# A change to a kernel

A Trainium2 kernel in raw Bass. Each change is traced through the code before it is run; then its result is given, and at the end why.

## The inputs

From the reference program:

~~~python
D_MODEL = 1024
BATCH = 1
SEQ = 256
DEPTH = 1
N_META = 16
GDN_HEADS = 8
GDN_DK = 128
GDN_DV = 128
CONV_WIDTH = 4
CHUNK = 64
ATT_HEADS = 8
ATT_KV_HEADS = 2
ATT_HD = 128
ATT_GROUP = ATT_HEADS // ATT_KV_HEADS
IDX_HEADS = 8
IDX_HD = 64
TOPK_MAX = 256
Q_BLOCK = 128
ROPE_THETA = 10000.0
D_FF = 4 * D_MODEL
EPS = 1e-6
GDN_QK_W = GDN_HEADS * GDN_DK
GDN_V_W = GDN_HEADS * GDN_DV
ATT_Q_W = ATT_HEADS * ATT_HD
ATT_KV_W = ATT_KV_HEADS * ATT_HD
SPLITS = (GDN_QK_W, GDN_QK_W, GDN_V_W, GDN_V_W, GDN_HEADS, GDN_HEADS,
          ATT_Q_W, ATT_KV_W, ATT_KV_W, IDX_HEADS * IDX_HD, IDX_HD, IDX_HEADS,
          D_MODEL, D_MODEL)
N_IN = sum(SPLITS)
DEPTH_2 = 2
N_A_LAYERS = DEPTH_2 // 2
N_B_LAYERS = DEPTH_2 - N_A_LAYERS
RET_HEADS = 4
RET_QK_DIM = D_MODEL // RET_HEADS
RET_V_DIM = 2 * RET_QK_DIM
RET_CHUNK = 128
DIFF_HEAD_DIM = 64
DIFF_HEADS = D_MODEL // (2 * DIFF_HEAD_DIM)
D_FF_2 = ((8 * D_MODEL // 3 + 127) // 128) * 128
CONV_WIDTH_2 = 3
ROPE_BASE = 10000.0
def setup_inputs(seed=0):
    out = dict(first_inputs(seed))
    for name, value in second_inputs(seed + 1).items():
        if name != "x":
            out[name + "_2"] = value
    return out
def setup_inputs(seed=0):
    import zlib
    import numpy as np
    out = dict(_drawn_inputs(seed))
    spreads = {}
    factors = {'post_mlp_norm': 2.693,
     'a_norm_post_2': 4.49,
     'kv_norm_2': 5.011,
     'b_norm_pre_2': 7.735,
     'b_norm_post_2': 63.671,
     'b_subln_2': 58.531,
     'ffn_norm_pre_2': 2.99,
     'ffn_norm_post_2': 4.402,
     'ffn_conv_b_2': 3.004}
    for name, (base, spread) in spreads.items():
        noise = np.random.default_rng([zlib.crc32(name.encode()), seed]).standard_normal(out[name].shape)
        drawn = base * np.exp(spread * noise) if base else spread * noise
        out[name] = __import__('jax').numpy.asarray(drawn.astype(out[name].dtype))
    for name, factor in factors.items():
        out[name] = (out[name] * factor).astype(out[name].dtype)
    return out
~~~

## The kernel

This version passes the check below. Parts that the changes do not touch are left out, as marked.

~~~python
import math
from contextlib import ExitStack
import numpy as np
import concourse.bass as bass
from concourse import mybir
F32 = mybir.dt.float32
F32R = mybir.dt.float32r
ALU = mybir.AluOpType
ACT = mybir.ActivationFunctionType
AX = mybir.AxisListType
P = 128
D = 1024
KT = D // P
NCOL = 256
META = 16
QLO = META - 4
SEQ = 256
T1 = META + SEQ
# ... lines 19 to 29 left out
STREAM = [("small", 1), ("qkv", 12), ("iq", 2), ("av", 1), ("ak", 1), ("aq", 4), ("gb", 4), ("z", 4),
# ... lines 31 to 42 left out
          ("alog", 8), ("dtb", 8), ("lam", 256)]
PCOL = {}
_at = 0
for _name, _count in PARAMS:
    PCOL[_name] = _at
# ... lines 48 to 55 stand in the diff
for _name, _count in CONST1:
    CCOL[_name] = _at
    _at += _count
NC1 = _at
_at = 0
for _name, _count in CONST2:
    CCOL[_name] = _at
    _at += _count
NC2 = _at
# ... lines 65 to 72 stand in the diff
             ("gate", 1), ("hi", 1), ("lo", 1), ("product", 1), ("squares", 1), ("root", 0), ("finish", 0),
             ("gate", 2), ("turn", 0), ("low", 0), ("hi", 2), ("lo", 2),
             ("gate", 3), ("finish", 1), ("hi", 3), ("lo", 3), ("product", 2), ("squares", 2),
             ("gate", 4), ("turn", 1), ("low", 1), ("hi", 4), ("lo", 4),
             ("gate", 5), ("hi", 5), ("lo", 5), ("product", 3), ("squares", 3), ("root", 2), ("finish", 2),
             ("gate", 6), ("turn", 2), ("low", 2), ("hi", 6), ("lo", 6), ("gate", 7), ("finish", 3), ("hi", 7), ("lo", 7)]
DIFF = [("dv", 0), ("dv", 1), ("dk", 0), ("dq", 0), ("dk", 1), ("dq", 1), ("dk", 2), ("dq", 2), ("dk", 3), ("dq", 3),
        ("dv", 2), ("dv", 3)]
STEP_SLOTS = ("iq", "av", "ak", "aq")
GATE_SLOTS = [(name, j) for name in ("gb", "z", "ga") for j in range(4)]
CHUNKS = [(META, P), (META + P, P), (0, META)]
# ... lines 84 to 86 left out
    def link(self, ins):
        ins.then_inc(self.sem, 1)
        self.n = self.n + 1
        self.eng.wait_ge(self.sem, self.n)
def slots(eng, name, step, body=4, chain=None, links=0, lead=0):
# ... lines 92 to 96 left out
        before = chain.n if chain else 0
# ... lines 98 to 106 left out
def program(nc, stream, params, const1, const2, x_in, x_tok, gains, y_out):
    ctx = ExitStack()
    with ctx:
# ... lines 110 to 112 left out
        def at(name, off, shape, dt=F32):
            return nc.alloc_sbuf_tensor_at(name, shape, dt, offset=base + off)
# ... lines 115 to 130 left out
        bcg = nxt("bcg", [P, 2, 17])
# ... lines 132 to 151 left out
        knorm, kroot, kgain, kgrow = (par[:, spare + 17 * n:spare + 17 * n + 17] for n in range(4))
        kmeta = par[0:META, spare + 68:spare + 76]
# ... lines 154 to 159 left out
        B = HB + 8704
# ... lines 161 to 163 left out
        aq = at("aq", B + 43520, [P, 8, SEQ])
        ak = at("ak", B + 51712, [P, 2, T1])
        av = at("av", B + 53888, [P, 3, NCOL])
        iq = at("iq", B + 56960, [P, 4, SEQ])
        ik = at("ik", B + 61056, [P, T1])
        ctmp = at("ctmp", B + 62144, [P, 2, 2, T1])
        lms = (at("lm", B + 62144, [P, 8, T1]), at("lm_b", HB, [P, 8, T1]))
        ibs = (at("ibias", B + 70848, [P, T1]), at("ibias_b", B + 112640, [P, T1]))
# ... lines 172 to 177 stand in the diff
        shi = at("shi", B + 43520, [P, 8, SEQ], F32R)
        slo = at("slo", B + 51712, [P, 8, SEQ], F32R)
        m1 = at("m1", B + 92672, [P, 8, SEQ])
        yo = at("yo", B + 101376, [P, 8, SEQ])
# ... lines 182 to 191 left out
        DEAD = PC + 4 * CCOL["cosa"]
# ... lines 193 to 207 left out
        on = at("on", B + 109568, [P, 2, 8, P])
# ... lines 209 to 266 left out
        AUX = [ctx.enter_context(nc.psum_tensor(f"aux{n}", [P, 512], F32)) for n in range(4)]
        def sem(name):
            return ctx.enter_context(nc.semaphore(name))
# ... lines 270 to 288 left out
        def S(name):
            if name not in named:
                named[name] = sem(name)
            return named[name]
        filled = [0] * 4
        USE = {}
        def use(bank, *names):
            for name in names:
                filled[bank] += 1
                USE[name] = (bank, filled[bank])
        def fill(name):
            bank, n = USE[name]
            if n > 1:
                nc.tensor.wait_ge(aux_free[bank], n - 1)
            return AUX[bank]
        def is_full(ins, name):
            ins.then_inc(aux_full[USE[name][0]], 1)
        def full(eng, name):
            bank, n = USE[name]
            eng.wait_ge(aux_full[bank], n)
            return AUX[bank]
        def is_free(ins, name):
            ins.then_inc(aux_free[USE[name][0]], 1)
# ... lines 312 to 315 left out
        def cst(name, rows=P, t=c1, lo=0, n=None):
            a = CCOL[name] + lo
            width = dict(CONST1 + CONST2)[name] - lo if n is None else n
            return t[0:rows, a:a + width]
        ident = cst("ident")
        use(2, "norm_mix")
        use(3, "small_t")
        turn_at = [0]
        def use_next(*names):
# ... lines 325 to 341 stand in the diff
            for hh in range(H1):
                use(hh % 2, f"tr{t}_{hh}")
                if hh % 4 == 3:
                    use(2 + hh // 4, f"pv{t}_{hh // 4}")
# ... lines 346 to 358 left out
        def use_pair(bank, name):
            for g in range(2):
                use(bank + g, f"{name}_{g}")
        for bank, name in ((0, "vt0_0"), (1, "kt0_0"), (2, "vt1_0"), (3, "kt1_0"), (0, "vt1_1"), (1, "kt1_1"),
                           (2, "gb0_0"), (3, "gb1_0"), (0, "gb1_1"), (1, "kk0_0"), (2, "kk1_0"), (3, "qk1_0"),
                           (0, "kk1_1"), (1, "qk1_1")):
            use(bank, name)
        for k in range(3):
            use(k, f"spread1_{k}")
        use_pair(2, "first_x1")
        use_pair(0, "x1_4")
        use(0, "v0_0")
# ... lines 371 to 403 left out
        for hh in range(4):
            use(hh, f"rs{hh}")
        for hh in range(4):
# ... lines 407 to 444 left out
        def mm3(out, s0, kt, cols, hi, lo, start, stop, swap=False):
# ... lines 446 to 453 left out
        def feature_slot(s0, pair, hi, lo, ready=None, t0=0):
# ... lines 455 to 482 left out
        def token_slot(s0, out, hi, lo, cols, m, t0):
            for kt in range(KT):
                ins = mm3(out, s0, kt, cols, hi[:, kt, t0:t0 + m], lo[:, kt, t0:t0 + m], kt == 0, kt == KT - 1,
                          swap=True)
# ... lines 487 to 499 left out
        pair_first = {}
# ... lines 501 to 516 left out
        def pe_layer(name, hi, lo, body=4, lead=0, ready=None, pre=None):
# ... lines 518 to 533 left out
            def step(s0, it, j):
# ... lines 535 to 543 left out
                else:
                    feature_slot(s0, u0 % 2, hi, lo, ready=ready if j == 0 else None,
                                 t0=QLO if name == "qkv" and j < 4 else 0).then_inc(slot_done, 1)
# ... lines 547 to 555 left out
        def pe_post_layer(pe, name, hi, lo, ready, kts, count, behind=None, pre=None):
# ... lines 557 to 590 left out
        def turn(pre, kt, c):
# ... lines 592 to 626 left out
        def bc(a, n):
            return a.unsqueeze(1).to_broadcast([a.shape[0], n, a.shape[1]])
# ... lines 629 to 635 left out
        def pair_done(eng, u):
            eng.wait_ge(pair_free[u % 2], u // 2 + 1)
# ... lines 638 to 678 left out
        def pool_body(pool, own):
            pool.wait_ge(S("rope"), 6)
            pool_low(pool, FIRST["gb"], FIRST["gb"] + 1)
            pool.wait_ge(S("rope"), 9)
# ... lines 683 to 766 left out
        def act_layer_out(act, own, name, pre=None):
# ... lines 768 to 796 left out
        def act_body(act, own):
# ... lines 798 to 813 left out
            def conv(s0, it, j):
# ... lines 815 to 818 left out
                for t in range(2):
                    col = (2 * j + t) * 4 + 3 + it * 32
                    t0 = QLO if j < 4 else 0
# ... lines 822 to 826 left out
                nc.scalar.activation(qkv[:, bass.ds(2 * j + 8 * it, 2), t0:T1], ctmp[:, u0 % 2, :, t0:T1], ACT.Silu)\
# ... lines 828 to 848 left out
        def act_attend(act, own):
# ... lines 850 to 852 left out
            is_free(nc.scalar.copy(small[0:META, 2, :], b[0:META, 64:88]), "small_t")
            def squares(w, dst, t0):
                nc.scalar.activation(dst[:, :, t0:T1], qkv[:, 8 * w:8 * w + 8, t0:T1], ACT.Square).then_inc(S("l2sq"), 1)
            squares(1, sqk, 0)
            def decay():
                after(act, "small_t")
                nc.scalar.activation(bg[:, :, 0:8], small[:, :, 0:8], ACT.Sigmoid)
                nc.scalar.activation(aexp[:], pcol("alog", 0, 8), ACT.Exp)
                act.wait_ge(S("g_arg"), 1)
# ... lines 862 to 867 stand in the diff
                if name == "av":
# ... lines 869 to 877 stand in the diff
                W = META + P + t * P
                for hh in range(4 * half, 4 * half + 4):
                    b = full(act, f"idx{t}_{hh}")
                    n = t * H1 + hh
                    if n >= 4:
                        act.wait_ge(S("relu_used"), n - 3)
                    is_free(nc.scalar.activation(irelu[:, hh % 4, 0:W], b[:, 0:W], ACT.Relu), f"idx{t}_{hh}")
            for step in PROJECT:
                if step[0] == "idx":
                    relus(step[1], step[2])
                    if step[2] == 0:
                        load_hi(FIRST[("av", "ak")[step[1]]] + 3, 0)
                elif step[0] == "avt":
                    act.wait_ge(S("pad"), 1)
                    b = full(act, "avt0")
# ... lines 893 to 905 stand in the diff
                    if step == ("iq", 1):
                        decay()
            gates = {"gb": gbs, "z": zs, "ga": gas}
            def gate_out(n, func=ACT.Copy):
                name, j = GATE_SLOTS[n]
                dst = gates[name]
                s, u = FIRST[name] + j, pair_first[name] + j
                act.wait_ge(slot_done, s + 1)
                nc.scalar.activation(dst[:, 2 * j:2 * j + 2], PS[u % 2][:, :, META:T1], func)\
                    .then_inc(pair_free[u % 2], 1)
                load_hi(s + 3, 0)
            def exponentials(t):
                W = META + P + t * P
# ... lines 919 to 925 left out
            after(act, "cum")
# ... lines 927 to 989 left out
        def turned_used(eng, t, hh):
            if hh >= 2 or t:
                t0, done = (t, hh - 2) if hh >= 2 else (t - 1, hh + 6)
                if done % 4 == 3:
                    full(eng, f"pv{t0}_{done // 4}")
                else:
                    eng.wait_ge(S("pv_mm"), pv_count(t0, done))
# ... lines 997 to 1005 left out
        def act_gdn(act, own):
# ... lines 1007 to 1040 left out
            nc.scalar.activation(gas[:, 6:8], PS[u % 2][:, :, META:T1], ACT.Sigmoid).then_inc(pair_free[u % 2], 1)
# ... lines 1042 to 1072 left out
            nc.scalar.activation(gss[:], gss[:], ACT.Sqrt, scale=1.0 / P).then_inc(S("ngroot"), 1)
# ... lines 1074 to 1080 left out
        def act_second(act, own):
# ... lines 1082 to 1138 left out
            def exponentials(n):
                for t in (1, 0):
                    W = P + t * P
# ... lines 1142 to 1264 left out
        def dve_layer_out(dve, own, name, pre=None):
# ... lines 1266 to 1269 left out
            def residual(c, lo, hi):
                nc.vector.scalar_tensor_tensor(ht[:, c, lo:hi], yt[:, c, lo:hi], rc[:, c:c + 1], ht[:, c, lo:hi],
                                               ALU.mult, ALU.add).then_inc(S("h_" + tag), 1)
# ... lines 1273 to 1363 left out
        def dve_body(dve, own):
# ... lines 1365 to 1367 left out
            pair_done(dve, 0)
# ... lines 1369 to 1371 left out
            def conv(s0, it, j):
                u0 = pair_first["qkv"] + j
                dve.wait_ge(S("conv_tap"), j + 1 + 4 * it)
                t0 = QLO if j < 4 else 0
                for tap in (2, 1, 0):
                    sh = 3 - tap
                    for t in range(2):
                        col = (2 * j + t) * 4 + tap + it * 32
                        ins = nc.vector.scalar_tensor_tensor(
                            ctmp[:, u0 % 2, t, t0 + sh:T1], PS[u0 % 2][:, t, t0:T1 - sh], pdyn("conv", col),
                            ctmp[:, u0 % 2, t, t0 + sh:T1], ALU.mult, ALU.add)
# ... lines 1383 to 1386 left out
            slots(dve, "qkv", conv, chain=own, links=2, lead=4)
            dve.wait_ge(c1_in, 16)
            dve.wait_ge(S("conv_silu"), 12)
            todo = list(rotations())
# ... lines 1391 to 1396 stand in the diff
                after(dve, name)
                own.link(nc.vector.tensor_tensor(x, x, bc(cst(c, lo=t0, n=W), n), ALU.mult))
                nc.vector.tensor_tensor(x, x, ctmp[:, 0, 0:n, 0:W], ALU.add).then_inc(S("rope"), 1)
                dve.wait_ge(S("rope"), step + 1)
            def scores(t, half):
                W = META + P + t * P
                for hh in range(4 * half, 4 * half + 4):
                    after(dve, f"idx{t}_{hh}")
# ... lines 1405 to 1408 left out
                    if hh == 0:
                        ins = nc.vector.scalar_tensor_tensor(iscore[:, 0:W], irelu[:, hh % 4, 0:W], w,
                                                             cst("past", lo=t * T1, n=W), ALU.mult, ALU.add)
                    else:
                        ins = nc.vector.scalar_tensor_tensor(iscore[:, 0:W], irelu[:, hh % 4, 0:W], w, iscore[:, 0:W],
                                                             ALU.mult, ALU.add)
                    ins.then_inc(S("relu_used"), 1)
            def top_bias(t, between=None):
                W = META + P + t * P
                past = cst("past", lo=t * T1, n=W)
                ibias = ibs[t]
                dve.wait_ge(S("relu_used"), t * H1 + H1)
                for n in range(ROUNDS):
                    if between and n == ROUNDS - 1:
                        between()
                    own.link(nc.vector.max(top8[:], iscore[:, 0:W]))
                    own.link(nc.vector.match_replace(iscore[:, 0:W], top8[:], iscore[:, 0:W], TAKEN))
                own.link(nc.vector.scalar_tensor_tensor(ibias[:, 0:W], iscore[:, 0:W], TAKEN, eps[:, 2:3].to_broadcast([P, W]),
                                                        ALU.is_equal, ALU.mult))
                own.link(nc.vector.scalar_tensor_tensor(ibias[:, 0:W], ibias[:, 0:W], -BIG, past, ALU.add, ALU.add))
            def decay_argument():
                after(dve, "small_t")
                nc.vector.tensor_tensor(gtmp[:, 0], small[:, :, 8:16], bc(pcol("dtb", 0, 8), 3), ALU.add)\
# ... lines 1432 to 1440 left out
            def decay_meta():
                b = full(dve, "sel")
                is_free(nc.vector.tensor_tensor(gtmp[:, 1], wide(b[:, 0:24], 8), bc(cst("head"), 3), ALU.mult), "sel")
                after(dve, "sel")
                nc.vector.tensor_reduce(bcg[:, :, 16:17], gtmp[:, 1, 0:2], AX.X, ALU.add)
                nc.vector.tensor_reduce(knorm[:, 16:17].unsqueeze(2), gtmp[:, 1, 2:3], AX.X, ALU.add).then_inc(S("bcg"), 1)
                dve.wait_ge(S("bcg"), 1)
                own.link(nc.vector.reciprocal(kgain, knorm))
                nc.vector.tensor_tensor(kgain, kgain, bcg[:, 0], ALU.mult).then_inc(S("kgain"), 1)
            def key_norms():
                b = full(dve, "l2t")
                nc.vector.tensor_scalar(kmeta, b[0:META, 40:48], EPS, None, ALU.add)
                nc.vector.tensor_scalar(gqn[:], wide(b[:, 0:32], 16)[:, :, 0:8], EPS, P * P * EPS, ALU.add, ALU.mult)
                is_free(nc.vector.tensor_scalar(knorm[:, 0:16].rearrange("p (c n) -> p c n", n=8),
                                                wide(b[:, 0:32], 16)[:, :, 8:16], EPS, None, ALU.add), "l2t")
            def decay_sums():
                b = full(dve, "cum")
# ... lines 1458 to 1460 left out
                is_free(nc.vector.tensor_tensor(ktsc[:, 8:9], b[:, 28:29], gcum[:, 16:17], ALU.subtract), "cum")
# ... lines 1462 to 1465 left out
            for step in PROJECT:
                if step == ("iq", 0):
                    load_lo(FIRST["ak"], 0)
                elif step[0] == "rot":
# ... lines 1470 to 1472 left out
                elif step[0] == "idx":
                    scores(step[1], step[2])
                elif step[0] == "l2t":
                    key_norms()
# ... lines 1477 to 1483 stand in the diff
            for t in range(2):
                W = META + P + t * P
                lm = lms[t]
                for hh in range(H1):
                    b = full(dve, f"log{t}_{hh}")
                    is_free(nc.vector.scalar_tensor_tensor(lm[:, hh, 0:W], b[:, 0:W], ATT_SCALE, ibs[t][:, 0:W],
                                                           ALU.mult, ALU.add), f"log{t}_{hh}")
# ... lines 1491 to 1494 left out
            for t in range(2):
                W = META + P + t * P
# ... lines 1497 to 1505 left out
            for t in range(2):
                for hh in range(1, H1, 2):
# ... lines 1508 to 1514 left out
                    is_free(nc.vector.tensor_copy(pT[0:META, 1, 2], b[0:META, 2 * P:3 * P]), f"tr{t}_{hh}")
            after(dve, "pv1_1")
            nc.vector.tensor_copy(mkv[:, 0].rearrange("p (h c) -> p h c", c=META), qkv[:, 8:16, 0:META])
            nc.vector.tensor_copy(mkv[:, 1].rearrange("p (h c) -> p h c", c=META), qkv[:, 16:24, 0:META])\
# ... lines 1519 to 1524 left out
            for j in range(4):
# ... lines 1526 to 1531 left out
                nc.vector.tensor_tensor(merged[:, a], merged[:, a], m1[:, a], ALU.add).then_inc(S("merged"), 1)
# ... lines 1533 to 1555 left out
        def dve_gdn(dve, own):
# ... lines 1557 to 1563 left out
            def tokens(s, g):
                b = full(dve, f"kt{s}_{g}")
                dst = ktok if s else kt0
# ... lines 1567 to 1606 left out
                        ins = nc.vector.tensor_tensor(als[a][:, w], ats[a][:, w], bc(cst("levels", n=P), w.stop - w.start),
                                                      ALU.mult)
# ... lines 1609 to 1683 left out
            levels = lambda n: cst("levels", lo=(n - FIRST_LEVEL + 1) * P, n=P)
# ... lines 1685 to 1766 left out
            nc.vector.tensor_tensor(gss[:], gss[:], gqn[:], ALU.add).then_inc(S("ngsum"), 1)
            dve.wait_ge(S("ngroot"), 1)
            own.link(nc.vector.reciprocal(gss[:], gss[:]))
            for g in range(2):
                a = slice(4 * g, 4 * g + 4)
                for s, src in ((1, on[:, 0, a]), (2, wide(AUX[USE[f"o2_{g}"][0]][:], P))):
                    r = gss[:, s - 1, a].unsqueeze(2).to_broadcast([P, 4, P])
                    ins = nc.vector.tensor_tensor(on[:, s - 1, a], src, r, ALU.mult)
# ... lines 1775 to 1790 left out
        def low_after(j):
            load_lo(FIRST["wbd"] + j + 3, 0)
        def rotations():
            yield "rot_ik", ik[:].unsqueeze(1), T1, "cosi", "sini", 0
# ... lines 1795 to 1803 stand in the diff
            after(dve, "rstd_ret")
            nc.vector.tensor_tensor(rcs[:, 0], cst("rcos", t=c2), rstd[:, 0:SEQ], ALU.mult)
            own.link(nc.vector.tensor_tensor(rcs[:, 1], cst("rsin", t=c2), rstd[:, 0:SEQ], ALU.mult))
            cos, sin = rcs[:, 0], rcs[:, 1]
            for name, dst in (("rq", rq), ("rk", rk)):
                for j in range(4):
# ... lines 1810 to 1812 left out
                    nc.vector.tensor_tensor(rt1[:], x, bc(cos, 2), ALU.mult)
                    nc.vector.tensor_tensor(rt2[:], x, bc(sin, 2), ALU.mult).then_inc(pair_free[u % 2], 1)
                    pair_done(dve, u)
                    nc.vector.tensor_tensor(dst[:, 2 * j], rt1[:, 0], rt2[:, 1], ALU.subtract)
                    own.link(nc.vector.tensor_tensor(dst[:, 2 * j + 1], rt1[:, 1], rt2[:, 0], ALU.add))
# ... lines 1818 to 1820 left out
            for hh in range(4):
                b = full(dve, f"rs{hh}")
                dec = cst("decay", t=c2, lo=hh * SEQ, n=SEQ)
                nc.vector.tensor_tensor(rp[:, hh, 0:SEQ], b[:, 0:SEQ], dec, ALU.mult)
                is_free(nc.vector.tensor_tensor(rp[:, hh, SEQ:384], b[:, SEQ:384], dec[:, 0:P], ALU.mult), f"rs{hh}")
            def finish(hh):
# ... lines 1827 to 1830 left out
                for j in (2 * hh, 2 * hh + 1):
                    pair_done(dve, pair_first["rg"] + j)
# ... lines 1833 to 1855 left out
            def project(name, j):
                dst = dk if name == "dk" else dq
# ... lines 1858 to 1862 left out
            def masked(n):
                for t in (1, 0):
                    W = P + t * P
                    past = cst("past2", t=c2, lo=t * SEQ, n=W)
# ... lines 1867 to 1876 left out
            def difference(n, between=()):
# ... lines 1878 to 1881 left out
                for t in range(2):
                    W = P + t * P
# ... lines 1884 to 1889 left out
                for hh in (2 * n, 2 * n + 1):
                    for t in range(2):
                        W = P + t * P
# ... lines 1893 to 1917 left out
            nc.vector.tensor_reduce(lamt[:, 0:2].unsqueeze(2), am[:, 0:2, 0:64], AX.X, ALU.add).then_inc(S("lam"), 1)
# ... lines 1919 to 1997 left out
        def pe_body(pe):
# ... lines 1999 to 2006 left out
            for c, (t0, m) in enumerate(CHUNKS):
                ins = nc.tensor.transpose(b[0:m, 32 * c:32 * c + 24], smf[0:24, t0:t0 + m], ident[0:24, 0:24])
            is_full(ins, "small_t")
            todo = list(rotations())
            def project(name, j):
# ... lines 2012 to 2014 left out
                if name in ("av", "ak"):
# ... lines 2016 to 2019 left out
            def feature_part(s, pair, k0, k1):
                for kt in range(k0, k1):
                    for t in range(2):
                        ins = mm3(PS[pair][:, t, META:T1], s, kt, slice(t * P, t * P + P), xhi[:, kt, META:T1],
                                  xlo[:, kt, META:T1], kt == 0, kt == KT - 1)
                return ins
            def values_turned():
                pair_done(pe, pair_first["av"])
                banks = [fill(f"avt{n}") for n in range(2)]
                for c, (t0, m) in enumerate(CHUNKS):
                    b, o = (banks[0], c * NCOL) if c < 2 else (banks[1], 0)
                    for t in range(2):
                        ins = nc.tensor.transpose(b[0:m, o + t * P:o + t * P + P], avf[:, t, t0:t0 + m], ident)
                    if c:
                        is_full(ins, f"avt{c - 1}")
            def gate_part(n, k0, k1):
                name, j = GATE_SLOTS[n]
                s, u = FIRST[name] + j, pair_first[name] + j
                if k0 == 0:
                    slot_in(s, 0)
                    pair_in(u, 0, 0)
                ins = feature_part(s, u % 2, k0, k1)
                if k1 == KT:
# ... lines 2043 to 2057 stand in the diff
                is_full(ins, name)
            def index_scores(t, half):
                W = META + P + t * P
                pe.wait_ge(S("rope"), 3)
                for hh in range(4 * half, 4 * half + 4):
                    b = fill(f"idx{t}_{hh}")
                    r = slice(64 * (hh % 2), 64 * (hh % 2) + 64)
                    is_full(nc.tensor.matmul(b[:, 0:W], iq[r, hh // 2, t * P:t * P + P], ik[r, 0:W], start=True,
                                             stop=True), f"idx{t}_{hh}")
            def decay_meta():
                pe.wait_ge(S("bg"), 1)
                b = fill("sel")
                nc.tensor.matmul(b[:, 0:16], cst("spread", META), bg[0:META, 2, :], start=True, stop=True)
                after(pe, "l2t")
                is_full(nc.tensor.matmul(b[:, 16:24], cst("spread", META), kmeta, start=True, stop=True), "sel")
            def head_rows():
                after(pe, "l2sum")
                b = fill("l2t")
                for c, (t0, m) in enumerate(CHUNKS):
                    ins = nc.tensor.transpose(b[0:m, 16 * c:16 * c + 16], rhead[0:16, t0:t0 + m], ident[0:16, 0:16])
                is_full(ins, "l2t")
            def decay_sums():
                pe.wait_ge(S("bcg"), 1)
                b = fill("cum")
                g = bcg[:, 1]
                nc.tensor.matmul(b[:, 0:16], cst("upper"), g[:, 0:16], start=True, stop=True)
                nc.tensor.matmul(b[:, 16:17], cst("upper16"), g[:, 16:17], start=True, stop=True)
                nc.tensor.matmul(b[:, 20:28], ones[:], g[:, 0:8], start=True, stop=True)
                is_full(nc.tensor.matmul(b[:, 28:29], cst("ones16"), g[:, 16:17], start=True, stop=True), "cum")
            def logits(t, h0, h1):
                W = META + P + t * P
                for hh in range(h0, h1):
                    b = fill(f"log{t}_{hh}")
                    is_full(nc.tensor.matmul(b[:, 0:W], aq[:, hh, t * P:t * P + P], ak[:, hh // 4, 0:W], start=True,
# ... lines 2092 to 2102 stand in the diff
                    values_turned()
                elif step[0] == "sel":
                    decay_meta()
                elif step[0] == "cum":
# ... lines 2107 to 2115 stand in the diff
            logits(0, 4, 6)
            gate_part(0, 6, 7)
            logits(0, 6, 8)
            gate_part(0, 7, 8)
            for q in range(4):
                logits(1, 2 * q, 2 * q + 2)
                gate_part(1, q, q + 1)
            gate_part(1, 4, 8)
            gate_part(2, 0, 8)
            for t in range(2):
                for hh in range(H1 + 1):
                    if hh % 4 == 0 and hh < H1:
                        pe.wait_ge(S("prob"), 2 * t + hh // 4 + 1)
                    if hh < H1:
                        b = fill(f"tr{t}_{hh}")
                        for c, (t0, m) in enumerate(CHUNKS):
                            if c == 1 and t == 0:
                                continue
                            ins = nc.tensor.transpose(b[0:m, c * P:c * P + P], lms[t][:, hh, t0:t0 + m], ident)
                        is_full(ins, f"tr{t}_{hh}")
                        gate_part(3 + t, hh, hh + 1)
                    if hh:
# ... lines 2138 to 2140 left out
                        b = fill(name) if g % 4 == 0 else AUX[USE[name][0]]
                        cs = [c for c in range(3) if t or c != 1]
                        for c in cs:
                            ins = nc.tensor.matmul(b[:, (g % 4) * P:(g % 4) * P + P],
                                                   av[:, c, (g // 4) * P:(g // 4) * P + P], pT[:, g % 2, c],
                                                   start=c == 0, stop=c == 2)
                        if g % 4 == 3:
                            is_full(ins, name)
# ... lines 2149 to 2186 left out
        def feat(s, base, q):
            if s == 0:
                return mkv[:, base // 8 - 1]
            t0 = META + (s - 1) * P
# ... lines 2191 to 2226 left out
        def pe_gdn(pe):
# ... lines 2228 to 2362 left out
            for n in range(4):
                pe.wait_ge(S("ngon"), n // 2 + 1)
                after(pe, f"o2_{n // 2}")
                b = fill(f"ng{n}")
                for q in range(2):
                    for s in range(2):
# ... lines 2369 to 2382 stand in the diff
            pair_in(u0, it, 2)
            for c in range(2):
                ins = token_slot(s0, PS[u0 % 2][:, c, 0:NCOL], hi, lo, slice(0, NCOL), P, c * P)
            ins.then_inc(slot_done, 1)
        def pe_tokens(pe, name, hi, lo):
            slots(pe, name, lambda s0, it, j: pe_token_slot(name, s0, it, j, hi, lo))
        def pe_second(pe):
# ... lines 2390 to 2395 left out
            for hh in range(4):
                b = fill(f"rs{hh}")
# ... lines 2398 to 2402 left out
                is_full(ins, f"rs{hh}")
            def product(hh):
                after(pe, f"rs{hh}")
                for j in (2 * hh, 2 * hh + 1):
                    pair_done(pe, pair_first["rv" if hh else "ra"] + j - (2 if hh else 0))
                banks = [fill(f"ro{hh}_{t}") for t in range(2)]
                ins = nc.tensor.matmul(banks[0][:], rp[:, hh, 0:P], rv[:, hh, 0], start=True, stop=True)
                is_full(ins, f"ro{hh}_0")
                nc.tensor.matmul(banks[1][:], rp[:, hh, P:SEQ], rv[:, hh, 0], start=True, stop=False)
                ins = nc.tensor.matmul(banks[1][:], rp[:, hh, SEQ:384], rv[:, hh, 1], start=False, stop=True)
                is_full(ins, f"ro{hh}_1")
# ... lines 2414 to 2427 left out
            def project(name, j, halves=(0, 1)):
                i = DIFF.index((name, j))
                s, u = FIRST["dx"] + i, pair_first["dx"] + i
                if 0 in halves:
                    slot_in(s, 0)
                    pair_in(u, 0, 0)
                    if name == "dq":
                        pe.wait_ge(aux_free[USE["turn_diff3"][0]], USE["turn_diff3"][1])
# ... lines 2436 to 2446 left out
            def scores(n):
                for name in ("dk", "dq"):
                    pair_done(pe, pair_first["dx"] + DIFF.index((name, n)))
                for t in (1, 0):
                    W = P + t * P
# ... lines 2452 to 2572 left out
def tiles_of(v):
    return np.ascontiguousarray(v.reshape(-1, P).T)
def slots_of(w):
    k, n = w.shape
    if k % D:
        w = np.concatenate([w, np.zeros((-k % D, n), w.dtype)])
        k = w.shape[0]
    return w.reshape(k // D, KT, P, n // NCOL, NCOL).transpose(3, 0, 2, 1, 4).reshape(-1, P, KT, NCOL)
def halves_of(w):
    w = np.concatenate([w, np.zeros((-w.shape[0] % 512, D), w.dtype)])
    return w.reshape(-1, 4, P, 2, 512).transpose(3, 0, 2, 1, 4).reshape(-1, P, KT, NCOL)
def mixed_of(k, q, v):
    s = {"dk": slots_of(k), "dq": slots_of(q), "dv": slots_of(v)}
    return np.stack([s[name][j] for name, j in DIFF])
def turned_halves_of(w):
    return halves_of(w).reshape(2, 2, P, KT, NCOL).transpose(1, 0, 2, 3, 4).reshape(-1, P, KT, NCOL)
def pairs_of(w):
    g, u = w[:, :FF2].reshape(D, FT2, P), w[:, FF2:].reshape(D, FT2, P)
    return slots_of(np.stack([g, u], 2).reshape(D, 2 * FF2))
def constants():
    f = np.float32
    i = np.arange(P)
    same16 = (i[:, None] // 16) == (i[None, :] // 16)
    up = i[:, None] <= i[None, :]
    c = {"ident": np.eye(P), "window": np.tile(np.arange(32) == 15, (P, 1)), "upper": up, "upper16": up & same16, "ones16": same16,
         "spread": (i[:, None] == i[None, :] % 16), "head": i[:, None] // 16 == np.arange(8)[None, :]}
# ... lines 2599 to 2602 left out
        col = i[None, :] // b
        lev.append(-((col % 2 == 1) & (i[:, None] // b == col - 1)).astype(f))
    c["levels"] = np.concatenate(lev, 1)
    pos = np.arange(T1, dtype=f)
    for tag, dim in (("a", 128), ("i", 64)):
# ... lines 2608 to 2618 stand in the diff
    inv = (f(1.0) / (f(10000.0) ** np.linspace(0.0, 1.0, P, dtype=f))).astype(f)
    ang = inv[:, None] * p2[None, :]
    c["rcos"], c["rsin"] = np.cos(ang), np.sin(ang)
    log_gamma = np.log1p(-np.power(2.0, -5.0 - np.arange(4)))
    rel = p2[None, :] - i[:, None]
    c["decay"] = np.concatenate([np.where(rel >= 0, np.exp(lg * np.maximum(rel, 0)) / 16.0, 0.0) for lg in log_gamma], 1)
    c["past2"] = np.concatenate([np.where(p2[None, :] <= (t * P + i)[:, None], 0.0, -BIG) for t in range(2)], 1)
    return (np.concatenate([np.asarray(c[n], f) for n, _ in CONST1], 1),
            np.concatenate([np.asarray(c[n], f) for n, _ in CONST2], 1))
def laid_out(v):
    w = v["w_in"][0]
    at = np.cumsum([0, 1024, 1024, 1024, 1024, 8, 8, 1024, 256, 256, 512, 64, 8, 1024, 1024])
    gq, gk, gv, gz, gb, ga, aq, ak, av, iq, ik, iw, gate_a, gate_b = (w[:, a:b] for a, b in zip(at[:-1], at[1:]))
    small = np.concatenate([ik, ik, gb, ga, iw, np.zeros((D, NCOL - 152), w.dtype)], 1)
    ain = v["a_w_in_2"][0]
    kv = v["w_kv_2"]
    parts = {"small": small, "qkv": w[:, 0:3072], "iq": iq, "av": av, "ak": ak, "aq": aq, "z": gz, "ga": gate_a,
# ... lines 2636 to 2640 left out
    for name, count in STREAM:
        if name[:2] == "fu":
            s = pairs_of(v["ffn_w_up_2"][int(name[2])])
        elif name == "dx":
            s = mixed_of(kv[:, 0:1024], v["b_w_q_2"][0], kv[:, 1024:2048])
        elif name == "do":
            s = turned_halves_of(parts[name])
        elif name in ("wout", "down", "ro"):
            s = halves_of(parts[name])
        elif name in ("fd0", "fd1"):
# ... lines 2651 to 2655 left out
    cols = {"pre_mix": tiles_of(v["pre_mix_norm"][0]),
# ... lines 2657 to 2661 left out
            "alog": np.tile(v["a_log"][0][None], (P, 1)), "dtb": np.tile(v["dt_bias"][0][None], (P, 1)),
            "lam": np.tile(v["b_lambda_2"][0].reshape(1, 256), (P, 1))}
# ... lines 2664 to 2671 left out
    return {"gains": np.tile(np.stack(post)[:, None], (1, P, 1)),
# ... lines 2673 to 2686 left out
~~~

## The check

Each version is built for the chip and then run in the instruction-level simulator with its race detector on. The run must end, and the outputs must be finite and agree with the reference within bounds. A version can fail by a data race, a semaphore race, a deadlock, NaN or inf, wrong values, a read of memory that it has not written, or a refusal by the build. The simulator fills memory that was never written with NaN and refuses most reads of bytes that still belong to an earlier tile. The race detector takes semaphore waits and drains, with what follows from them, as order. Queue order serves between TensorE's matmuls and transposes, except in the row-tile case below; on another engine it does not order a compute instruction's write after an earlier compute instruction's read, whatever the distance. It also counts as data races, when nothing orders them, two engines on one PSUM bank and 32-partition quadrant, reads included; two matmuls from different row tiles of one tiling mode into one bank and quadrant; and two Pool instructions in which different Q7 cores both read or both write the same 16 partitions, the cores being counted from each operand's start partition. A wait on an engine's compute instruction covers its earlier compute instructions. Most reads of SBUF or PSUM bytes last written under another tensor's name are refused, padding included.

## Change 1, to the kernel above

~~~diff
--- before.py
+++ after.py
@@ -48,8 +48,7 @@
     _at += _count
 NPAR = _at
 CONST1 = [("ident", 128), ("window", 32), ("upper", 128), ("upper16", 128), ("ones16", 128), ("spread", 128), ("head", 8),
-          ("levels", 4 * 128), ("cosa", T1), ("sina", T1), ("cosi", T1), ("sini", T1), ("turna", 128),
-          ("turni", 128), ("past", 2 * T1)]
+          ("levels", 4 * 128), ("cosa", T1), ("sina", T1), ("cosi", T1), ("sini", T1), ("turni", 128), ("past", 2 * T1)]
 CONST2 = [("rcos", SEQ), ("rsin", SEQ), ("decay", 4 * SEQ), ("past2", 2 * SEQ)]
 CCOL = {}
 _at = 0
@@ -65,8 +64,9 @@
 NLEVEL = 7
 FIRST_LEVEL = 4
 BLOCK = 1 << FIRST_LEVEL
-PROJECT = [("rot", 0), ("iq", 0), ("iq", 1), ("rot", 1), ("rot", 2), ("av", 0), ("idx", 0, 0), ("lo", "aq", 0), ("lo", "aq", 1),
-           ("l2", 0), ("idx", 0, 1), ("l2t", 0), ("sel", 0), ("ak", 0), ("avt", 0), ("top", 0), ("cum", 0), ("idx", 1, 0), ("lo", "aq", 2), ("rot", 3), ("rot", 4),
+PROJECT = [("rot", 0), ("iq", 0), ("iq", 1), ("rot", 1), ("rot", 2), ("av", 0), ("idx", 0, 0), ("lo", "aq", 0),
+           ("l2", 0), ("idx", 0, 1), ("lo", "aq", 1), ("l2", 1), ("l2t", 0), ("ak", 0), ("avt", 0), ("top", 0),
+           ("sel", 0), ("idx", 1, 0), ("cum", 0), ("lo", "aq", 2), ("rot", 3), ("rot", 4),
            ("aq", 0), ("idx", 1, 1), ("lo", "aq", 3), ("aq", 1), ("rot", 5), ("top", 1), ("aq", 2), ("rot", 6), ("aq", 3),
            ("rot", 7)]
 RETENTION = [("gate", 0), ("hi", 0), ("lo", 0), ("product", 0), ("squares", 0),
@@ -172,6 +172,8 @@
         iscore = at("iscore", B + 71936, [P, T1])
         iwork = at("iwork", B + 73024, [P, T1])
         irelu = at("irelu", B + 74112, [P, 4, T1])
+        akr = at("akr", B + 67584, [P, 2, T1])
+        aqr = at("aqr", B + 82560, [P, 8, SEQ])
         zs = at("zs", B + 76288, [P, 8, SEQ])
         gas = at("gas", B + 84480, [P, 8, SEQ])
         gbs = at("gbs", B + 92672, [P, 8, SEQ])
@@ -325,17 +327,21 @@
             for name in names:
                 use(turn_at[0] % 4, name)
                 turn_at[0] += 1
-        ROT = ["rot_ik", "rot_iq0", "rot_iq1", "rot_ak0", "rot_ak1"] + [f"rot_aq{n}" for n in range(4)]
+        ROT = ["rot_ik", "rot_iq0", "rot_iq1"]
         for step in PROJECT:
             if step[0] == "rot":
-                use_next(ROT[step[1]])
+                if step[1] < 3:
+                    use_next(ROT[step[1]])
+            elif step == ("idx", 0, 1):
+                others = [b for b in range(4) if b != USE["l2sum"][0]]
+                for hh in range(4, 8):
+                    use(others[hh % 3], f"idx0_{hh}")
             elif step[0] == "idx":
                 use_next(*[f"idx{step[1]}_{hh}" for hh in range(4 * step[2], 4 * step[2] + 4)])
             elif step[0] == "avt":
                 use_next("avt0", "avt1")
-            elif step[0] in ("l2", "l2t", "sel", "cum"):
+            elif step[0] in ("l2t", "sel", "cum") or step == ("l2", 0):
                 use_next({"l2": "l2sum"}.get(step[0], step[0]))
-        use_next(ROT[8])
         for t in range(2):
             use_next(*[f"log{t}_{hh}" for hh in range(H1)])
         for t in range(2):
@@ -862,6 +868,9 @@
                 own.link(nc.scalar.activation(gtmp[:, 1], gtmp[:, 0], ACT.Abs))
                 own.link(nc.scalar.activation(gtmp[:, 1], gtmp[:, 1], ACT.Exp, scale=-1.0))
                 nc.scalar.activation(gtmp[:, 1], gtmp[:, 1], ACT.Ln, bias=ones[:, 0:1]).then_inc(S("g_ln"), 1)
+            def exchange(dst, src):
+                for lo in (0, 64):
+                    act.dma_start(dst[lo:lo + 64], src[64 - lo:P - lo]).then_inc(S("swap"), 16)
             def project_out(name, j):
                 s, u = FIRST[name] + j, pair_first[name] + j
                 act.wait_ge(slot_done, s + 1)
@@ -869,9 +878,14 @@
                     nc.scalar.copy(avf[:], PS[u % 2][:, :, 0:T1]).then_inc(pair_free[u % 2], 1)
                 elif name == "ak":
                     nc.scalar.copy(ak[:], PS[u % 2][:, :, 0:T1]).then_inc(pair_free[u % 2], 1)
+                    pair_done(act, u)
+                    exchange(akr[:], ak[:])
                 else:
                     dst = iq if name == "iq" else aq
                     nc.scalar.copy(dst[:, 2 * j:2 * j + 2], PS[u % 2][:, :, META:T1]).then_inc(pair_free[u % 2], 1)
+                    if name == "aq":
+                        pair_done(act, u)
+                        exchange(aqr[:, 2 * j:2 * j + 2], aq[:, 2 * j:2 * j + 2])
                 if name not in ("av", "ak"):
                     load_hi(s + 3, 0)
             def relus(t, half):
@@ -893,13 +907,13 @@
                     is_free(nc.scalar.copy(av[:, 0:2], wide(b[:], NCOL)), "avt0")
                     b = full(act, "avt1")
                     is_free(nc.scalar.copy(av[0:META, 2], b[0:META, 0:NCOL]), "avt1")
-                elif step[0] == "l2":
+                elif step[0] == "cum":
+                    act.wait_ge(S("bcg"), 1)
+                    own.link(nc.scalar.activation(kroot, knorm, ACT.Sqrt))
+                elif step == ("l2", 1):
                     b = full(act, "l2sum")
                     is_free(nc.scalar.copy(rhead[0:16, 0:T1], b[0:16, 0:T1]), "l2sum")
                 elif step[0] in STEP_SLOTS:
-                    if step[0] == "ak":
-                        act.wait_ge(S("bcg"), 1)
-                        own.link(nc.scalar.activation(kroot, knorm, ACT.Sqrt))
                     project_out(step[0], step[1])
                     if step == ("iq", 0):
                         squares(0, sqq, META)
@@ -1391,6 +1405,13 @@
             def rotate(step):
                 name, x, W, c, sn, t0 = todo[step]
                 n = x.shape[1]
+                if step > 2:
+                    dve.wait_ge(S("swap"), 32 * max(1, step - 3))
+                    nc.vector.tensor_tensor(name, name, bc(cst(sn, lo=t0, n=W), n), ALU.mult)
+                    own.link(nc.vector.tensor_tensor(x, x, bc(cst(c, lo=t0, n=W), n), ALU.mult))
+                    nc.vector.tensor_tensor(x, x, name, ALU.add).then_inc(S("rope"), 1)
+                    dve.wait_ge(S("rope"), step + 1)
+                    return
                 b = full(dve, name)
                 is_free(nc.vector.tensor_tensor(ctmp[:, 0, 0:n, 0:W], wide(b[:, 0:n * W], W),
                                                 bc(cst(sn, lo=t0, n=W), n), ALU.mult), name)
@@ -1477,7 +1498,7 @@
                 elif step[0] == "sel":
                     decay_meta()
                 elif step[0] == "top":
-                    top_bias(step[1], between=None if step[1] else decay_sums)
+                    top_bias(step[1], between=decay_sums if step[1] else None)
                 elif step[0] == "lo":
                     low_of(step[1], step[2])
             rotate(8)
@@ -1795,9 +1816,9 @@
             for n in range(2):
                 yield f"rot_iq{n}", iq[:, 2 * n:2 * n + 2], SEQ, "cosi", "sini", META
             for n in range(2):
-                yield f"rot_ak{n}", ak[:, n:n + 1], T1, "cosa", "sina", 0
+                yield akr[:, n:n + 1], ak[:, n:n + 1], T1, "cosa", "sina", 0
             for n in range(4):
-                yield f"rot_aq{n}", aq[:, 2 * n:2 * n + 2], SEQ, "cosa", "sina", META
+                yield aqr[:, 2 * n:2 * n + 2], aq[:, 2 * n:2 * n + 2], SEQ, "cosa", "sina", META
         def dve_second(dve, own):
             dve_idle_layer("ra")
             dve.wait_ge(c2_in, 16)
@@ -2043,15 +2064,11 @@
                     ins.then_inc(slot_done, 1)
             def rotation(step):
                 name, x, W, c, sn, t0 = todo[step]
-                turn = cst("turni" if c == "cosi" else "turna")
+                turn = cst("turni")
                 if name == "rot_ik":
                     pair_done(pe, 0)
-                elif name[:6] == "rot_iq":
+                else:
                     pair_done(pe, pair_first["iq"] + int(name[6:]))
-                elif name[:6] == "rot_ak":
-                    pair_done(pe, pair_first["ak"])
-                else:
-                    pair_done(pe, pair_first["aq"] + int(name[6:]))
                 b = fill(name)
                 for n in range(x.shape[1]):
                     ins = nc.tensor.matmul(b[:, n * W:n * W + W], turn, x[:, n], start=True, stop=True)
@@ -2092,11 +2109,12 @@
                                              stop=True), f"log{t}_{hh}")
             for step in PROJECT:
                 if step[0] == "rot":
-                    rotation(step[1])
+                    if step[1] < 3:
+                        rotation(step[1])
                 elif step[0] == "idx":
                     index_scores(step[1], step[2])
                 elif step[0] == "l2":
-                    pe_head_sums(pe)
+                    pe_head_sums(pe, step[1])
                 elif step[0] == "l2t":
                     head_rows()
                 elif step[0] == "avt":
@@ -2107,9 +2125,7 @@
                     decay_sums()
                 elif step[0] in STEP_SLOTS:
                     project(step[0], step[1])
-            gate_part(0, 0, 2)
-            rotation(8)
-            gate_part(0, 2, 5)
+            gate_part(0, 0, 5)
             pe.wait_ge(S("rope"), 9)
             logits(0, 0, 4)
             gate_part(0, 5, 6)
@@ -2369,14 +2385,16 @@
                         ins = nc.tensor.transpose(b[:, q * SEQ + s * P:q * SEQ + s * P + P], on[:, s, 2 * n + q], ident)
                 is_full(ins, f"ng{n}")
                 branch(3, 4 + n, 5 + n)
-        def pe_head_sums(pe):
-            b = fill("l2sum")
-            pe.wait_ge(S("l2sq"), 2)
-            for n in (*range(8, 16), *range(8)):
+        def pe_head_sums(pe, part):
+            if part == 0:
+                pe.wait_ge(S("l2sq"), 2)
+            b = AUX[USE["l2sum"][0]] if part else fill("l2sum")
+            for n in (*range(13, 16), *range(8)) if part else range(8, 13):
                 src, t0 = (sqk, 0) if n >= 8 else (sqq, META)
                 a = CCOL["window"] + 15 - n
                 ins = nc.tensor.matmul(b[0:16, t0:T1], c1[:, a:a + 16], src[:, n % 8, t0:T1], start=n == 8, stop=n == 7)
-            is_full(ins, "l2sum")
+            if part:
+                is_full(ins, "l2sum")
         def pe_token_slot(name, s0, it, j, hi, lo):
             u0 = pair_first[name] + j
             slot_in(s0, it)
@@ -2608,11 +2626,11 @@
         inv = (f(10000.0) ** (-np.arange(0, dim, 2, dtype=f) / f(dim))).astype(f)
         ang = pos[None, :] * inv[i % (dim // 2)][:, None]
         c["cos" + tag], c["sin" + tag] = np.cos(ang), np.sin(ang)
-        turn = np.zeros((P, P), f)
-        for m in range(P):
-            lo = m % dim < dim // 2
-            turn[m + dim // 2 if lo else m - dim // 2, m] = -1.0 if lo else 1.0
-        c["turn" + tag] = turn
+    c["sina"] = np.where((i < 64)[:, None], -c["sina"], c["sina"])
+    c["turni"] = np.zeros((P, P), f)
+    for m in range(P):
+        lo = m % 64 < 32
+        c["turni"][m + 32 if lo else m - 32, m] = -1.0 if lo else 1.0
     past = [np.where(pos[None, :] <= (META + t * P + i)[:, None], 0.0, -BIG) for t in range(2)]
     c["past"] = np.concatenate(past, 1)
     p2 = np.arange(SEQ, dtype=f)
~~~

### Trace

1. The hunks in order.
- CONST1 drops `turna`.
- PROJECT moves `sel` after `("top", 0)`, moves `cum` after `("idx", 1, 0)`, and splits `l2` in two.
- `akr` (B+67584) and `aqr` (B+82560) are new SBUF tensors.
- The PSUM plan: only rot 0..2 take a bank, `idx0_4..7` go to three banks beside `l2sum`, and `use_next(ROT[8])` goes.
- ACT gains `exchange`, which issues DMAs on semaphore `swap`. ACT's rhead copy moves to `("l2", 1)`, and the kroot Sqrt moves to `cum`.
- DVE `rotate` for step > 2 uses `swap`, and `decay_sums` moves from top 0 to top 1. `rotations` yields the new tensors.
- PE `rotation` shrinks, `pe_head_sums` splits, and the gate parts before `rope` 9 merge.
- The constants fold the sign into `sina`.

2. Constants. Old turna: for output m < 64 the source is m+64 with factor -1, otherwise m-64 with +1. The new path copies halves: `dst[lo:lo+64] <- src[64-lo:P-lo]`. For lo=0 that is src[64:128], and for lo=64 it is src[0:64]. The minus sign sits in rows i < 64 of `sina`. The product is the same. `turni` with dim 64 keeps its blocks. `turna` has no printed reader left, and offsets come from CCOL. This closes.

3. Space and aliasing. akr spans 2·272·4 = 2176 bytes, B+67584..69760, past ctmp's end at B+66496 and inside `lm` (B+62144..70848). DVE writes `lm` only after `rotate(8)`, so the akr reads precede it. aqr spans 8192 bytes, B+82560..90752. It overlaps the tail of zs and part of gas, but not irelu, which ends at B+78464. zs outputs begin at gate 4, which PE computes after `pe.wait_ge(S("rope"), 9)`. The placement of sqk and sqq is left out. ACT passes the full `l2sum` at `("l2", 1)` before either exchange, so their PE readers are finished. No fault shows here.

4. Split head sums. Part 0 runs n = 8..12 with start at n==8. Part 1 runs 13..15, then 0..7 with stop at 7. Between them come `idx0_4..7` matmuls, and the bank of `l2sum` must stay clear of them. The turn counter has rot0, 1, 2 on 0, 1, 2, then idx0_0..3 on 3, 0, 1, 2, then l2sum at turn 7 on bank 3. `others` = [0,1,2], so idx0_4 is on 1, idx0_5 on 2, idx0_6 on 0, idx0_7 on 1. The Trainium skill's PSUM page makes the zero region one bank, so bank 3's partial sums survive. idx0_7 waits for idx0_4's release by the ACT relu, which has n=4 and needs relu_used 1, obtained from scores(0,0). That part moves.

5. The `swap` waits. `32 * max(1, step - 3)` gives 32, 32, 64, 96, 128, 160 for steps 3..8. Exchanges raise it by 32 each in the order ak, aq0, aq1, aq2, aq3. Can aq0's increments arrive while the wait for 32 is open? ACT's path to aq0 is relus(1,0), which need relu_used 5..8 from scores of t=0, then `act.wait_ge(S("bcg"), 1)`, then slot_done. None of these follows DVE's `rotate(3)`, and ACT never waits on `swap`. The skill's DMA page says that DMAs sharing a semaphore in flight can fill each other's count, and that completion is not FIFO per issuer. So 32 can be reached with part of ak's exchange missing. This is a real semaphore hazard, kept for ranking.

6. Remaining bank turns. After l2sum the turn is 8: l2t on 0, avt0 on 1, avt1 on 2, sel on 3, idx1_0..3 on 0, 1, 2, 3 (turns 12..15), cum at turn 16 on bank 0. Rot 3 and rot 4 formerly took banks here and now take none. idx1_4..7 take turns 17..20, banks 1, 2, 3, 0. So idx1_7 follows cum on bank 0.

7. Uses of bank 0 by count: rot_ik 1, idx0_1 2, idx0_6 3, l2t 4, idx1_0 5, cum 6, idx1_7 7. `fill("idx1_7")` executes `nc.tensor.wait_ge(aux_free[bank], n - 1)`, which waits for 6. The sixth release belongs to cum: `is_free(nc.vector.tensor_tensor(ktsc[:, 8:9], b[:, 28:29], ...), "cum")`, inside DVE's `decay_sums`.

8. When does DVE run `decay_sums`? The changed line is `between=decay_sums if step[1] else None`, so only in `top_bias(1)`. There `dve.wait_ge(S("relu_used"), t * H1 + H1)` asks for 16 (H1 being 8 heads), and DVE has already gone through `scores(1, 1)` in queue order. At hh=7 that has `after(dve, "idx1_7")`, for which the ACT relu must have read a full idx1_7. The printed dispatch has no `cum` branch for DVE, and ACT's `cum` branch only takes the root.

9. The cycle, walked. PE issues cum after bcg, projects aq0, fills idx1_4, 5 and 6 on banks 1, 2, 3 (held earlier by idx1_1..3, released by relus), then stops at idx1_7 with aux_free[0] at 5. ACT's relus(1,1) stop at `full(act, "idx1_7")`. DVE's scores(1,1) stop at hh=7 on the same name. `decay_sums`, which would make aux_free[0] six, stands behind that on DVE's queue. No other engine gives bank 0 its sixth release. The same cycle exists on every schedule.

10. Could an earlier release make up the count? Each name has one `is_free`, and the five earlier names give exactly five. Was the old order free of this? There `decay_sums` ran inside top 0, before scores(1,0), so cum was released before any later index bank was needed. Moving both `cum` and `decay_sums` removes that.

11. Other places, briefly. PE `cum` waits for bcg, set by DVE's `sel` after top 0. PE's `sel` needs bg and l2t, both earlier. `exchange` follows `pair_done(act, u)`, so the copied ak and aq data has landed before the DMA reads it. In-place rotation of x follows the swap wait, subject to step 5. In `rotate` the akr product precedes `own.link`, whose wait covers earlier DVE instructions, so the sum reads finished data.

12. Weighing. Two faults stand: the shared `swap` count, whose effect depends on DMA timing though a detector may name it, and the cycle PE idx1_7 → cum release → DVE scores(1,1) → idx1_7, which no timing avoids. The certain one ranks first. The forecast is a deadlock at the fill of idx1_7, with a semaphore race on `swap` as the main alternative.

Verdict before the run: it deadlocks (chance of passing: 3 in 100).

### Result

The version failed with a semaphore race.

~~~text
SemaphoreRace: Activation (I-775) increments semaphore 160:swap from 32 to 48 and is not ordered after DVE (I-2951)'s wait for it >= 32, which can be met by Activation (I-747) (incremented it to 16), Activation (I-748) (incremented it to 32) and also by Activation (I-748) (incremented it to 32) and this update: on hardware the wait may pass after either.
~~~

## Trying a fix

Step 5 found this: I-747 and I-748 are likely `ak`'s two DMAs, I-775 the first of `aq0`'s, and I-2951 `rotate`'s wait for 32. Each exchange must follow its predecessor's completion. The patch also breaks steps 7 to 9's cycle by keeping idx1_4..7 off `cum`'s bank.

~~~diff
--- before.py
+++ after.py
@@ -333,8 +333,8 @@
                 if step[1] < 3:
                     use_next(ROT[step[1]])
-            elif step == ("idx", 0, 1):
-                others = [b for b in range(4) if b != USE["l2sum"][0]]
+            elif step in (("idx", 0, 1), ("idx", 1, 1)):
+                others = [b for b in range(4) if b != USE["cum" if step[1] else "l2sum"][0]]
                 for hh in range(4, 8):
-                    use(others[hh % 3], f"idx0_{hh}")
+                    use(others[hh % 3], f"idx{step[1]}_{hh}")
             elif step[0] == "idx":
                 use_next(*[f"idx{step[1]}_{hh}" for hh in range(4 * step[2], 4 * step[2] + 4)])
@@ -869,5 +869,7 @@
                 own.link(nc.scalar.activation(gtmp[:, 1], gtmp[:, 1], ACT.Exp, scale=-1.0))
                 nc.scalar.activation(gtmp[:, 1], gtmp[:, 1], ACT.Ln, bias=ones[:, 0:1]).then_inc(S("g_ln"), 1)
-            def exchange(dst, src):
+            def exchange(n, dst, src):
+                if n:
+                    act.wait_ge(S("swap"), 32 * n)
                 for lo in (0, 64):
                     act.dma_start(dst[lo:lo + 64], src[64 - lo:P - lo]).then_inc(S("swap"), 16)
@@ -880,5 +882,5 @@
                     nc.scalar.copy(ak[:], PS[u % 2][:, :, 0:T1]).then_inc(pair_free[u % 2], 1)
                     pair_done(act, u)
-                    exchange(akr[:], ak[:])
+                    exchange(0, akr[:], ak[:])
                 else:
                     dst = iq if name == "iq" else aq
@@ -886,5 +888,5 @@
                     if name == "aq":
                         pair_done(act, u)
-                        exchange(aqr[:, 2 * j:2 * j + 2], aq[:, 2 * j:2 * j + 2])
+                        exchange(j + 1, aqr[:, 2 * j:2 * j + 2], aq[:, 2 * j:2 * j + 2])
                 if name not in ("av", "ak"):
                     load_hi(s + 3, 0)
~~~

ACT now waits for 32, 64, 96 and 128 before the four aq exchanges, so every later increment follows those that DVE's wait counted. No wait depends on DVE. idx1_4..7 take banks 2, 3, 1, 2; `idx1_7` needs only the relu of `idx1_4`, and `cum` keeps bank 0 until `decay_sums`. The logits start at turn 17, the same bank as turn 21. Left-out readers of `kroot` or earlier owners of akr's and aqr's bytes could still fail. Chance of passing: 77 in 100.

The patched version passed the check.

The pass confirms that the two edits together suffice under the check; neither was run alone, nor was the patched version run on a chip. The waits in `exchange` cure the shared count, but give up overlap between successive exchanges. The bank hunk takes `idx1_4` to `idx1_7` from four banks to three. The try's "likely" can be dropped: only `exchange` raises `swap`, ACT issues the `ak` exchange first, and so the rises to 16 and 32 are `ak`'s and the one to 48 is `aq` 0's first. The try's "must follow its predecessor's completion" is stricter than the rule, since a semaphore for each exchange would also keep the counts apart. The forecast's doubts about left-out `kroot` readers and earlier owners of bytes did not show.

## Why change 1 failed

The deciding rule is that, when one semaphore counts several DMAs, an increment a wait did not count is safe only when it is ordered after that wait or after the increments that the wait counted. Before the change the `ak` and `aq` rotations had no such count: they went through TensorE and a PSUM bank, guarded by its full and free counts. For the cycle, a bank's next fill must not wait for a release that stands behind that fill's own reader in queue order.

A chip can be harmed. The Trainium skill's DMA page says completion is not FIFO per issuing engine. Passing early, `rotate` would multiply an `akr` not wholly landed, and the `ak` DMAs would still read `ak` while it is rewritten in place. How often that would happen is not run.

The trace in hindsight. Step 12 went wrong. Step 5 had the reported fault. Step 12 then wrote that its effect "depends on DMA timing though a detector may name it" and put the cycle first as the certain one. The missing order is itself the violation, so both faults were certain by the code and position decided which was reported. In PROJECT, `("aq", 0)` precedes `("idx", 1, 1)`. ACT therefore issues the `aq` 0 exchange before its relus can stop at `idx1_7`, and step 9 itself had PE project `aq` 0 before stopping there.

Step 10 overstates the old order. There `cum` was on bank 0 and `idx1_0` on bank 1, so PE could fill `idx1_0` before `cum` was released; the first to wait for that release was `idx1_3`. What kept the old order free of the cycle is that `decay_sums` stood ahead of `scores(1, 0)` on DVE's queue.

The cycle of steps 6 to 9 recounts correctly, but no run showed it: the race was reported first, and the patched version removes both at once.

To carry over. When one semaphore counts several DMAs, check for each wait that every later DMA's increment is ordered after that wait or after the increments it counts. One ordered after neither is a fault under this check even if timing would hide it, so rank it against a deadlock by which is reached first.
